# A change to a kernel

A Trainium2 kernel in raw Bass. Each change is traced through the code before it is run; then its result is given, and at the end why.

## The inputs

From the reference program:

~~~python
D_MODEL = 1024
BATCH = 1
SEQ = 512
DEPTH = 1
N_META = 16
BLOCK = 128
WINDOW = 128
HEAD_DIM = 64
A_HEADS = D_MODEL // 256
A_V_DIM = 2 * HEAD_DIM
A_WIDTH = A_HEADS * A_V_DIM
B_HEADS = D_MODEL // 128
B_KV_HEADS = max(1, B_HEADS // 4)
B_GROUP = B_HEADS // B_KV_HEADS
B_WIDTH = B_HEADS * HEAD_DIM
D_FF = -(-8 * D_MODEL // (3 * 256)) * 256
EPS = 1e-6
QA_W = A_HEADS * 2 * HEAD_DIM
KA_W = A_HEADS * 2 * HEAD_DIM
VA_W = A_WIDTH
QB_W = B_WIDTH
KB_W = B_KV_HEADS * HEAD_DIM
VB_W = B_KV_HEADS * HEAD_DIM
GATE_W = D_MODEL
PROJ_W = QA_W + KA_W + VA_W + QB_W + KB_W + VB_W + 2 * GATE_W
DEPTH_2 = 2
N_A_LAYERS = (DEPTH_2 + 1) // 2
N_C_LAYERS = DEPTH_2 // 2
D_FF_2 = 4 * D_MODEL
NEG = -1e30
CONV_WIDTH = D_MODEL // 2
CONV_GROUPS = 8
CONV_K = 3
MLA_HEADS = 8
MLA_NOPE = 64
MLA_ROPE = 32
MLA_V = 64
MLA_KV_RANK = 256
MLA_Q_RANK = 3 * MLA_KV_RANK
ROPE_THETA = 10000.0
MLA_Q_BLOCK = 128
A_IN = 3 * CONV_WIDTH + MLA_Q_RANK + MLA_KV_RANK + MLA_ROPE
NSA_HEADS = 16
def setup_inputs(seed=0):
    out = dict(first_inputs(seed))
    for name, value in second_inputs(seed + 1).items():
        if name != "x":
            out[name + "_2"] = value
    return out
def setup_inputs(seed=0):
    import zlib
    import numpy as np
    out = dict(_drawn_inputs(seed))
    spreads = {}
    factors = {'subln_gain': 3.862,
     'sink_logits': 8.0,
     'a_q_norm_2': 8.0,
     'a_kv_norm_2': 4.289,
     'c_cmp_pe_k_2': 8.0}
    for name, (base, spread) in spreads.items():
        noise = np.random.default_rng([zlib.crc32(name.encode()), seed]).standard_normal(out[name].shape)
        drawn = base * np.exp(spread * noise) if base else spread * noise
        out[name] = __import__('jax').numpy.asarray(drawn.astype(out[name].dtype))
    for name, factor in factors.items():
        out[name] = (out[name] * factor).astype(out[name].dtype)
    return out
~~~

## The kernel

This version passes the check below. Parts that the changes do not touch are left out, as marked.

~~~python
from collections import defaultdict
from contextlib import ExitStack
import numpy as np
import concourse.bass as bass
from concourse import mybir
from concourse.alu_op_type import AluOpType as ALU
ACT = mybir.ActivationFunctionType
AX = mybir.AxisListType
F32 = mybir.dt.float32
F16 = mybir.dt.float16
BF16 = mybir.dt.bfloat16
P = 128
T = 512
NQ = T // P
M = 16
TM = T + M
D = 1024
KD = D // P
HD = 64
# ... lines 20 to 23 left out
EPS = 1e-6
WS = 64.0
NEG = -1e30
NCMP = 31
NCP = 32
# ... lines 29 to 36 left out
LEAD = 4
LEADS = ("qa", "ffgu", "cv", "up0", "kvc", "up1")
SIX = ("ffgu", "cv", "up0", "up1")
# ... lines 40 to 42 left out
        self.name, self.kind, self.n, self.k, self.width, self.o0, self.tau0 = name, kind, n, k, width, o0, tau0
    def tile(self, j, k):
        if self.name in LEADS and j < LEAD:
            return self.tau0 + k * LEAD + j
        return self.tau0 + (j * self.k + k if self.kind == "T" else k * self.width)
class Plan:
    def __init__(self):
        self.st, self.order = {}, []
        self.o = self.tau = self.ms = 0
        self.out_ms, self.unit_ms, self.out_tau, self.marks = [], {}, [], set()
        for name, kind, n, k, width in STAGES:
# ... lines 54 to 66 left out
            else:
                for t in range(n):
                    for kk in range(k):
                        tau = self.tau + kk * width
                        last = kk == k - 1
# ... lines 72 to 83 left out
        self.bank, self.before = [], []
        turn, last = 0, {}
# ... lines 86 to 124 left out
STAGES = (
# ... lines 126 to 129 left out
    + [("wo", "T", KD, KD, 1), ("ffgu", "T", 2 * KFF1, KD, 1), ("ffd", "T", KD, KFF1, 1),
# ... lines 131 to 136 left out
       ("cwo", "T", KD, KD, 1), ("up1", "T", KFF2, KD, 1), ("dn1", "T", KD, KFF2, 1)]
)
RHS = [("x0", 8), ("qa", 4), ("qb", 4), ("ka", 4), ("kb", 1), ("ya", 4), ("yb", 4), ("mrg", 8), ("x1", 8), ("ff", KFF1), ("xb", 8), ("conv", 4),
       ("ckv", 2), ("cq", 6), ("kr", 1), ("kn", 4), ("qr", 2), ("qn", 4), ("ymla", 4), ("p1", 8), ("h0", KFF2), ("p2", 8), ("z", 4), ("pe", 1),
       ("ks", 2), ("kw", 2), ("hid", 2), ("q2", 8), ("ynsa", 8), ("p3", 8), ("h1", KFF2)]
SRC = [("mrg", 8), ("ff", KFF1), ("xb", 8), ("conv", 4), ("p1", 8), ("h0", KFF2), ("p2", 8), ("hid", 2),
       ("p3", 8), ("h1", KFF2), ("out", 8)]
# ... lines 144 to 150 stand in the diff
BAND = (((0, 0, 0, 2 * P), (3, 2 * P, 2 * P, 2 * P)), ((1, 0, 0, 3 * P),), ((2, 0, P, 3 * P),))
class Kind:
    def __init__(self, name, tiles, branches, pre, nat, keys, extra, rhs):
        self.name, self.tiles, self.branches, self.pre = name, tiles, branches, pre
        self.nat, self.keys, self.extra, self.rhs = nat, keys, extra, rhs
# ... lines 156 to 164 left out
        self.last = half == 1 and b == kind.branches - 1
# ... lines 166 to 221 left out
        return t if t is not None and t.kind.name in ("diff", "win") else None
# ... lines 223 to 240 left out
        last = {}
# ... lines 242 to 250 left out
        for _, _, c in r.pre:
# ... lines 252 to 323 left out
    for _ in range(3):
# ... lines 325 to 365 left out
CONSTANTS, KEEP_TO = const_columns()
# ... lines 367 to 378 left out
def build_program(nc, x_in, stream, consts, params, aux, out):
    ctx = ExitStack()
    with ctx:
        def sb(name, shape, dt=F32):
            return ctx.enter_context(nc.sbuf_tensor(name, shape, dt))
        def sem(name):
            return ctx.enter_context(nc.semaphore(name))
# ... lines 386 to 388 left out
        X = sb("X", [P, KD, TM])
        xx = sb("xx", [P, KD, 2, TM], F16)
        xx32 = xx[:, :, :, :].rearrange("p a b c -> p (a b c)").bitcast(F32).rearrange("p (a b) -> p a b", a=KD)
        xa = [xx[:, :, 0, :], xx[:, :, 1, :]]
        sq = sb("sq", [P, 2, TM])
        acc = sb("acc", [P, TM])
        rs = sb("rs", [P, TM])
        rn = sb("rn", [P, NQ + 1])
        rt = sb("rt", [P, 2, NQ + 1])
        diag = sb("diag", [P, TM])
        rsq = sb("rsq", [P, T])
        rnk = sb("rnk", [P, NQ])
        tmp = sb("tmp", [P, 4, T])
        src = sb("src", [P, 2, T])
        ident = sb("ident", [P, P])
# ... lines 404 to 409 left out
        ones = sb("ones", [P, P])
# ... lines 411 to 429 left out
        ARENA = 20800
# ... lines 431 to 464 left out
        ya4, _ = view(qd0, [4, 2, T], F16)
        yb4, _ = view(qw0, [4, 2, T], F16)
        ya_, yb_ = ([a[:, :, x, :] for x in range(2)] for a in (ya4, yb4))
        mg, at = pair(0, [KD, T])
        ffh, at = pair(0, [KFF2, T])
        stage_c, _ = view(ARENA - KEEP_TO, [KEEP_TO])
        cos, at = view(0, [T])
        sin, at = view(at, [T])
        mx, at = pair(at, [KD, T])
# ... lines 474 to 478 left out
        vpad, _ = view(at, [2 + T])
# ... lines 480 to 495 left out
        cbias_t, _ = view(at, [4, T])
# ... lines 497 to 502 left out
        m_att, _ = view(6080, [8, T])
# ... lines 504 to 550 left out
        pT = ctx.enter_context(nc.psum_tensor("pT", [P, 2, 512], F32))
        pO = ctx.enter_context(nc.psum_tensor("pO", [P, 2, 512], F32))
# ... lines 553 to 561 left out
        mm_done = sem("mm_done")
        evicted = sem("evicted")
        computed = sem("computed")
        rhs_hi = sem("rhs_hi")
        rhs_ready = sem("rhs_ready")
        squared = sem("squared")
        sq_summed = sem("sq_summed")
        norm_mm = sem("norm_mm")
        mean_ready = sem("mean_ready")
        rstd_ready = sem("rstd_ready")
        diag_ready = sem("diag_ready")
        norm_wide = sem("norm_wide")
        rs_ready = sem("rs_ready")
        dve_chain = sem("dve_chain")
# ... lines 576 to 614 left out
        S = PL.st
        def pcol(name, k=0, n=1):
            a = PARAM[name][0]
            return par[:, a + k:a + k + n]
        def out_bank(o):
            b = PL.bank[o]
            return pS[:, b, :] if b < 4 else (pT, pO)[b - 4][:, 0, :]
        def pe_bank(c):
            return (pO, pT)[c][:, 1, 0:1]
        def rope_bank(n):
            return (pT, pO, pT)[n][:, 0, :]
        def nat_bank(c):
            return ring_bank(NAT_BANK[c])
        def ring_bank(b):
# ... lines 629 to 634 stand in the diff
        @block.gpsimd
        def _(pool):
            pool.wait_ge(basics_ready, 1)
            def norm_power(name, meta=False):
                pool.wait_ge(mean_ready, NORM[name] + 1)
                if meta:
                    pool.tensor_tensor(rt[0:M, 1, NQ:NQ + 1], rt[0:M, 0, NQ:NQ + 1], half_neg[0:M, 0:1], ALU.pow)
                pool.tensor_tensor(rt[:, 1, 0:NQ], rt[:, 0, 0:NQ], half_neg[:, 0:NQ], ALU.pow).then_inc(rstd_ready, 1)
# ... lines 643 to 664 left out
            pool.wait_ge(mm_done, PL.out_ms[S["ffd"].o0 + KD - 1])
            pool.wait_ge(rstd_ready, NORM["xb"] + 1)
# ... lines 667 to 681 left out
        def _(pe):
            unit = [-1]
            def weights(tau, n=1):
                u = tau // TPU
                if u != unit[0]:
                    pe.wait_ge(lo_split, u + 1)
                    unit[0] = u
                a = (tau % TPU) * P
                return w_hi[:, u % WR, a:a + n * P], w_lo[:, u % WR, a:a + n * P]
# ... lines 691 to 701 stand in the diff
                    wh, wl = weights(tau)
                    ah, al = rhs(0, k), rhs(1, k)
                    f, l = k == 0, k == s.k - 1
                    if meta is not None:
                        mps, mr = meta
                        pe.matmul(mps, wh, mr(0, k), start=f, stop=False)
                        pe.matmul(mps, wh, mr(1, k), start=False, stop=False)
                        pe.matmul(mps, wl, mr(0, k), start=False, stop=l)
                    pe.matmul(ps, wh, ah, start=f, stop=False)
                    pe.matmul(ps, wh, al, start=False, stop=False)
                    mm = pe.matmul(ps, wl, ah, start=False, stop=l)
                    if (tau, 0) in PL.marks:
                        mm.then_inc(mm_done, 1)
            def out_N(s, lhs, meta=None):
                w = s.width * P
                for t in range(NQ):
# ... lines 718 to 720 left out
                    for k in range(s.k):
                        tau = s.tile(0, k)
                        wh, wl = weights(tau, s.width)
# ... lines 724 to 730 left out
                        mm = pe.matmul(ps, lhs(1, k)[:, a], wh, start=False, stop=l)
                        if (tau, t) in PL.marks:
                            mm.then_inc(mm_done, 1)
            def of(a):
                return lambda q, k: a[q][:, k, 0:T]
            xr = of(xa)
# ... lines 737 to 759 stand in the diff
                    pe.matmul(pO[0:M, 1, 4:5], acc[:, T:TM], ones[:, 0:1], start=True, stop=True)
                for t in range(NQ):
# ... lines 762 to 774 stand in the diff
                    pe.wait_ge(nat_exped, last[1])
                elif last is not None:
                    pe.wait_ge(lse_rows, last[1])
            def extra_scores(kind, n, c):
                ring_free("nat", c)
                ps = nat_bank(c)
                for tile in range(2 * KINDS[kind].tiles):
                    for qi in (range(NQ) if kind != "nsa" else (n,)):
# ... lines 783 to 789 left out
                        mm = pe.matmul(ps[:, at:at + w], q2[:, qs], k2[:, k0:k0 + w], start=False, stop=True)
                mm.then_inc(nat_scored, 1)
            def nat_scores(t, i):
# ... lines 793 to 797 left out
                for qi, c0, k0, n in t.nat[i]:
# ... lines 799 to 802 left out
                    if t.kind.name == "win":
                        b0 = P - qi * P + k0
                        mm = pe.matmul(ps[:, c0:c0 + n], sident[:, 4 * t.half + t.j, :], near[:, b0:b0 + n], start=False, stop=True)
                    elif t.kind.name == "diff":
                        mm = pe.matmul(ps[:, d:d + P], sident[:, 2 * t.j + 1, :], near[:, P:2 * P], start=False, stop=True)
                    else:
                        mm = pe.matmul(ps[:, d:d + P], identb[:, :], causal[:, :], start=False, stop=True)
                mm.then_inc(nat_scored, 1)
            def key_scores(t, i):
# ... lines 812 to 817 left out
                if i == len(t.keys):
                    k0, w = (KC0, NCP) if t.kind.name == "nsa" else (KM0, KM0)
                    for half in range(2):
                        blk = 2 * (t.j % 2) + half if t.kind.name == "nsa" else half
                        at = k0 - w * blk
                        for x, (q, k) in enumerate(extra_passes(t.kind.name, 2 * t.j + half)):
                            mm = pe.matmul(ps, k[:, at:at + P], q, start=half == 0 and x == 0, stop=half == 1 and x == 1)
                    mm.then_inc(key_scored, 1)
                    return
                for kb, c0, q0, n in t.keys[i]:
# ... lines 828 to 831 left out
                    if t.kind.name == "win":
                        b0 = P - kb * P + q0
                        mm = pe.matmul(ps[:, c0:c0 + n], sident[:, 4 * t.half + t.j, :], near[:, b0:b0 + n], start=False, stop=True)
                    elif t.kind.name == "diff":
                        mm = pe.matmul(ps[:, d:d + P], sident[:, 2 * t.j + 1, :], near[:, P:2 * P], start=False, stop=True)
                    else:
                        mm = pe.matmul(ps[:, d:d + P], causal[:, :], identb[:, :], start=False, stop=True)
# ... lines 839 to 861 left out
            def turn_lse(t):
# ... lines 863 to 869 left out
                for qi in range(NQ):
                    mm = pe.transpose(t16[:, qi * P:(qi + 1) * P], lse_cols[:, qi, :], identh[:, :])
# ... lines 872 to 908 left out
            pe.wait_ge(rs_ready, 1)
# ... lines 910 to 913 left out
            pe.wait_ge(evicted, S["qb"].o0 + 2)
            out_N(S["vb"], full, meta=pO[0:M, 0, 0:P])
            pe.wait_ge(tables_ready, 1)
            pe.wait_ge(evicted, S["vb"].o0 + NQ)
# ... lines 918 to 921 left out
            for n in range(KD):
# ... lines 923 to 926 left out
                out_T(S[f"mrg_a{n}"], 0, of(ya_))
                out_T(S[f"mrg_b{n}"], 0, of(yb_))
            for j in range(KD):
                out_T(S["wo"], j, of(mg), rhs_wait=None if j else PL.r["mrg"])
            lead(S["ffgu"], "x1", "ffgu")
# ... lines 932 to 939 stand in the diff
            for j in range(2):
                out_T(S["ckv"], j, xr)
            out_T(S["kr"], 0, xr)
            norm_sum("ckv")
            out_T(S["cq"], 0, xr)
            norm_spread("ckv")
            def rope(n, o):
                pe.wait_ge(evicted, o + 1)
# ... lines 948 to 961 left out
            out_T(S["qr"], 0, of(cqs), rhs_wait=PL.r["cq"])
# ... lines 963 to 965 left out
            rope(2, S["qr"].o0 + 1)
            for j in range(4):
                out_T(S["qn"], j, of(cqs))
            pe.wait_ge(zeroed, ZERO_MLA)
            pe.wait_ge(rope_laid, 16 * 12)
            pe.wait_ge(evicted, S["qn"].o0 + 1)
# ... lines 972 to 986 stand in the diff
                out_T(S["kw"], j, xr)
            pe.wait_ge(rhs_ready, PL.r["ks"])
            for c, name in enumerate(("ck1", "cv1")):
                s = S[name]
                bank_free(s.o0)
                ps = out_bank(s.o0)[:, 0:2 * NCMP].rearrange("p (a n) -> p a n", a=2)
                bs = pe_bank(c)
                for k in range(CL):
                    tau = s.tile(0, k)
                    wh, wl = weights(tau)
# ... lines 997 to 1004 left out
                    mm = pe.matmul(ps, wl, rh, start=False, stop=l)
                    if (tau, 0) in PL.marks:
                        mm.then_inc(mm_done, 1)
# ... lines 1008 to 1010 left out
            out_T(S["ck2"], 0, lambda q, k: hid[q][:, 0, 0:2 * NCMP], n_cols=2 * NCMP, rhs_wait=PL.r["hid"])
# ... lines 1012 to 1014 left out
            wh, wl = weights(s.tau0)
            for a in range(2):
# ... lines 1017 to 1020 left out
                mm = pe.matmul(ps, hh, wl, start=False, stop=True)
            mm.then_inc(mm_done, 1)
            out_N(S["gt"], full)
            pe.wait_ge(evicted, S["gt"].o0 + NQ)
            pe.wait_ge(rhs_ready, PL.r["q2"] + 8)
            pe.wait_ge(aux_loaded, 16 * 10)
# ... lines 1027 to 1034 stand in the diff
            n_hi = [0]
            stop = [S["mrg_ga0"].tau0]
            def split_hi(tau_last, look=LOOK + 1, most=WR):
                need, most = tau_last // TPU + 1, n_hi[0] + most
                while n_hi[0] < min(max(need, min(need + look, stop[0] // TPU)), max(need, most)):
                    u = n_hi[0]
                    act.wait_ge(raw_loaded[u % RAW], 16 * (u // RAW + 1))
                    if u >= WR:
                        act.wait_ge(mm_done, PL.unit_ms[u - WR])
                    act.activation(w_hi[:, u % WR, :], w_raw[:, u % RAW, :], ACT.Copy, scale=WS).then_inc(hi_split, 1)
                    n_hi[0] += 1
            def out_of(s, j=0):
                split_hi(PL.out_tau[s.o0 + j], most=splits(s, j))
            def hi(r, dst, a, scale=1.0):
                act.activation(dst, a, ACT.Identity, scale=scale).then_inc(rhs_hi, 1)
            def hi_parts(name, dst):
                for n, (a, j) in enumerate(dst):
# ... lines 1052 to 1061 stand in the diff
                to = rs if to is None else to
                if meta:
                    act.activation(to[:, T:TM], pO[:, 1, 8:8 + M], ACT.Copy, scale=f)
                act.activation(to[:, 0:T], pT[:, 1, :], ACT.Copy, scale=f).then_inc(rs_ready, 1)
            def head_parts(name, j, dst):
                out_of(S[name], j)
                act.wait_ge(evicted, S[name].o0 + j + 1)
                for half in range(2):
                    rows = head_rows(half)
                    ins = act.activation(dst(half)[rows], src[rows, j % 2, :], ACT.Identity)
                ins.then_inc(rhs_hi, 1)
# ... lines 1073 to 1075 left out
            def nat_exp(c):
                t, i = CHUNKS[c]
                act.wait_ge(nat_maxed, c + 1)
                for qi, c0, k0, n in t.nat[i]:
                    a = nat_bank(c)[:, c0:c0 + n]
                    x = 4 * t.b + qi
                    ins = act.activation(a, a, ACT.Exp, bias=stat(st_max, t)[:, x:x + 1], accum_out=stat(st_sum, t)[:, x:x + 1])
                ins.then_inc(nat_exped, 1)
            def key_exp(t, i):
# ... lines 1085 to 1088 left out
                else:
                    act.wait_ge(key_scored, u + 1)
                    a = pS[:, u % 3, :]
                    if i < len(t.keys):
                        _, c0, _, n = t.keys[i][-1]
# ... lines 1094 to 1195 left out
            for n in range(KD):
                for c, name in enumerate(("ga", "gb")):
                    s = S[f"mrg_{name}{n}"]
                    out_of(s)
                    act.wait_ge(evicted, s.o0 + 1)
                    act.activation(tmp[:, c, :], tmp[:, c, :], ACT.Tanh, scale=0.5).then_inc(act_out, 1)
                out_of(S[f"mrg_a{n}"])
                out_of(S[f"mrg_b{n}"])
                act.wait_ge(computed, PL.s["mrg"] + n + 1)
                hi(PL.r["mrg"] + n, mg[0][:, n, :], src[:, n % 2, :], 0.5 / WS)
            for n in range(KD):
                out_of(S["wo"], n)
                act.wait_ge(evicted, S["wo"].o0 + n + 1)
# ... lines 1209 to 1211 left out
            for n in range(KFF1):
                out_of(S["ffgu"], 2 * n)
                act.wait_ge(evicted, S["ffgu"].o0 + 2 * n + 1)
                act.activation(tmp[:, 1, :], tmp[:, 0, :], ACT.Tanh, scale=0.5).then_inc(act_out, 1)
                out_of(S["ffgu"], 2 * n + 1)
                act.wait_ge(computed, PL.s["ff"] + n + 1)
                hi(PL.r["ff"] + n, ffh[0][:, n, :], src[:, n % 2, :])
            for n in range(KD):
# ... lines 1220 to 1226 stand in the diff
                square(PL.q["xb"] + n, X[:, n, 0:T])
            norm_copy("xb")
            for n in range(4):
                for j in range(3):
                    out_of(S["cv"], 3 * n + j)
                act.wait_ge(computed, PL.s["conv"] + n + 1)
                hi(PL.r["conv"] + n, mx[0][:, n, :], src[:, n % 2, :])
            for name, n_, dst in (("ckv", 2, cks), ("cq", 6, cqs)):
                for n in range(n_):
                    out_of(S[name], n)
                    act.wait_ge(evicted, S[name].o0 + n + 1)
# ... lines 1238 to 1256 left out
                act.wait_ge(rope_done, 2 + j)
                hi(PL.r["qr"] + j, qrp[0][:, j, :], qr[:, j, :])
            for j in range(4):
                head_parts("qn", j, lambda half: qm[:, 0, 2 * j + half, :])
# ... lines 1261 to 1271 stand in the diff
                    act.wait_ge(computed, PL.s[p_name] + n + 1)
                    hi(PL.r[p_name] + n, xa[0][:, n, 0:T], X[:, n, 0:T], pcol(g_in, n))
                    square(PL.q[p_name] + n, X[:, n, 0:T])
            def mlp(lay, p_in, h):
                norm_copy(p_in)
                for n in range(KFF2):
                    out_of(S[f"up{lay}"], n)
                    act.wait_ge(computed, PL.s[h] + n + 1)
# ... lines 1280 to 1284 left out
            for j in range(4):
                out_of(S["kvc"], j)
                act.wait_ge(evicted, S["kvc"].o0 + j + 1)
# ... lines 1288 to 1293 left out
            for c, name in enumerate(("ck1", "cv1")):
                out_of(S[name], 0)
                act.wait_ge(tanh_in, 1 + c + 1)
                act.activation(tmp[:, 2, 0:2 * NCMP], tmp[:, 2, 0:2 * NCMP], ACT.Tanh,
                               scale=0.7978845608028654).then_inc(act_out, 1)
                act.wait_ge(computed, PL.s["hid"] + c + 1)
# ... lines 1300 to 1318 left out
        def _(dve):
            n_lo = [0]
            stop = [S["mrg_ga0"].tau0]
            chain = [0]
            last_lo = [0]
            def formed(s, j):
                split_lo(PL.out_tau[s.o0 + j], look=0)
                dve.wait_ge(mm_done, PL.out_ms[s.o0 + j])
            def link(ins):
                chain[0] += 1
                return ins.then_inc(dve_chain, 1)
            def sync():
                dve.wait_ge(dve_chain, chain[0])
# ... lines 1332 to 1339 left out
            def out_of(s, j=0):
                o = s.o0 + j
                split_lo(PL.out_tau[o], most=splits(s, j))
                dve.wait_ge(mm_done, PL.out_ms[o])
                return out_bank(o)
            def lo(r, dst, a, h, scale=1.0):
                last_lo[0] = r + 1
                dve.wait_ge(rhs_hi, r + 1)
                dve.scalar_tensor_tensor(out=dst, in0=a, scalar=scale, in1=h, op0=ALU.mult,
                                         op1=ALU.subtract).then_inc(rhs_ready, 1)
            def add_square(name, k, n=T):
# ... lines 1351 to 1360 stand in the diff
                    link(dve.tensor_scalar(rt[0:M, 0, NQ:NQ + 1], pO[0:M, 1, 4:5], 1.0 / n, EPS, ALU.mult, ALU.add))
                dve.tensor_scalar(rt[:, 0, 0:NQ], pO[:, 1, 0:NQ], 1.0 / n, EPS, ALU.mult, ALU.add).then_inc(mean_ready, 1)
# ... lines 1363 to 1368 stand in the diff
                if meta:
                    link(dve.tensor_scalar(rn[0:M, NQ:NQ + 1], rt[0:M, 1, NQ:NQ + 1], 1.0 / WS, None, ALU.mult))
# ... lines 1371 to 1377 stand in the diff
                norm_done(name)
            def evict(s, j, dst, r=rs):
                ps = out_of(s, j)
                dve.tensor_tensor(dst, ps, r[:, 0:T], ALU.mult).then_inc(evicted, 1)
            def evict_scaled(s, j, dst, f, r=rs):
                ps = out_of(s, j)
                dve.scalar_tensor_tensor(out=dst, in0=ps, scalar=f, in1=r[:, 0:T], op0=ALU.mult,
                                         op1=ALU.mult).then_inc(evicted, 1)
            def evict_N(s, t, dst, w, rcol):
                ps = out_of(s, t)
                dve.tensor_scalar(dst, ps[:, 0:w], rcol, None, ALU.mult).then_inc(evicted, 1)
            def parts_of(name, dst, f=1.0, rcol=None, r=rs):
                s, r0 = S[name], PL.r[name]
                for n in range(len(dst) + 1):
                    if n < len(dst):
# ... lines 1393 to 1398 left out
                        if rcol is not None:
                            ins = dve.tensor_scalar(to, ps[:, 0:w], rcol[:, n:n + 1], None, ALU.mult)
                        elif f != 1.0:
                            ins = dve.scalar_tensor_tensor(out=to, in0=ps, scalar=f, in1=r[:, 0:T], op0=ALU.mult,
                                                           op1=ALU.mult)
                        else:
                            ins = dve.tensor_tensor(to, ps, r[:, 0:T], ALU.mult)
                        ins.then_inc(evicted, 1)
# ... lines 1407 to 1415 left out
            def head_lo(r, hi_, lo_, again, j):
                dve.wait_ge(rhs_hi, r + 1)
                last_lo[0] = r + 1
                for half in range(2):
                    rows = head_rows(half)
                    ins = dve.tensor_tensor(lo_(half), src[rows, j % 2, :], hi_(half)[rows], ALU.subtract)
                for half in range(2):
                    if again is not None:
                        ins = dve.tensor_copy(again(half), hi_(half)[head_rows(half)])
# ... lines 1425 to 1631 left out
            link(dve.tensor_copy(ident[:, :], stage_c[:, CONST["ident"][0]:CONST["ident"][1]]))
# ... lines 1633 to 1636 left out
            dve.tensor_copy(identb[:, :], table("ident"))
            dve.tensor_copy(identh[:, :], table("ident"))
# ... lines 1639 to 1641 left out
                dve.tensor_scalar(sident[:, h, :], table("ident"), 2.0 ** -(h + 1), None, ALU.mult)
# ... lines 1643 to 1697 left out
            for n in range(KD):
                for c, name in enumerate(("ga", "gb")):
                    evict(S[f"mrg_{name}{n}"], 0, tmp[:, c, :])
                for c, name in enumerate(("a", "b")):
# ... lines 1702 to 1704 left out
                    dve.scalar_tensor_tensor(out=tmp[:, 2 + c, :], in0=tmp[:, c, :], scalar=1.0, in1=ps, op0=ALU.add,
                                             op1=ALU.mult).then_inc(evicted, 1)
                moved(s, 0)
                dve.tensor_tensor(src[:, n % 2, :], tmp[:, 2, :], tmp[:, 3, :], ALU.add).then_inc(computed, 1)
                lo(PL.r["mrg"] + n, mg[1][:, n, :], src[:, n % 2, :], mg[0][:, n, :], 0.5 / WS)
            def residual(s, n, f):
                ps = out_of(s, n)
                dve.scalar_tensor_tensor(out=X[:, n, 0:T], in0=ps, scalar=f, in1=X[:, n, 0:T], op0=ALU.mult,
                                         op1=ALU.add).then_inc(evicted, 1)
# ... lines 1714 to 1721 left out
            for n in range(KFF1):
                evict(s, 2 * n, tmp[:, 0, :])
                evict(s, 2 * n + 1, tmp[:, 2, :])
                dve.wait_ge(act_out, 17 + n + 1)
                link(dve.scalar_tensor_tensor(out=tmp[:, 3, :], in0=tmp[:, 1, :], scalar=1.0, in1=tmp[:, 0, :],
                                              op0=ALU.add, op1=ALU.mult))
                sync()
                dve.tensor_tensor(src[:, n % 2, :], tmp[:, 3, :], tmp[:, 2, :], ALU.mult).then_inc(computed, 1)
                lo(PL.r["ff"] + n, ffh[1][:, n, :], src[:, n % 2, :], ffh[0][:, n, :])
# ... lines 1731 to 1743 stand in the diff
            norm("xb")
            link(dve.memset(vpad[:, 0:2], 0.0))
            s = S["cv"]
            for n in range(4):
# ... lines 1748 to 1760 left out
                dve.tensor_tensor(src[:, n % 2, :], tmp[:, 2, :], tmp[:, 0, :], ALU.mult).then_inc(computed, 1)
                lo(PL.r["conv"] + n, mx[1][:, n, :], src[:, n % 2, :], mx[0][:, n, :])
            def latent(name, n, dst):
                evict(S[name], n, src[:, n % 2, :])
                if name == "cq" and n == 0:
                    dve.wait_ge(norm_mm, NORM["ckv"] + 1)
                add_square(name, n)
                lo(PL.r[name] + n, dst[1][:, n, :], src[:, n % 2, :], dst[0][:, n, :], pcol("g_" + name, n))
            def rope(n):
# ... lines 1770 to 1776 left out
                dve.tensor_tensor(a, tmp[:, 0, :], tmp[:, 1, :], ALU.add).then_inc(rope_done, 1)
# ... lines 1778 to 1793 left out
            for t in range(NQ):
                ps = out_of(S["vm"], t).rearrange("p (j a d) -> p j a d", j=4, a=2)
                for half in range(2):
                    ins = dve.tensor_scalar(vzm[:, t, :, 2 * half * HD:(2 * half + 1) * HD], ps[:, :, half, :], rnk[:, t:t + 1], None,
                                            ALU.mult)
                ins.then_inc(evicted, 1)
            for j in range(2):
                moved(S["qr"], j)
                rope(1 + j)
                lo(PL.r["qr"] + j, qrp[1][:, j, :], qr[:, j, :], qrp[0][:, j, :])
            head_parts("qn", 4, lambda j, half: qm[:, 0, 2 * j + half, :], lambda j, half: qm[head_rows(half), 1, 2 * j + half, :],
# ... lines 1805 to 1826 stand in the diff
                for n in range(KFF2 + 1):
                    if n < KFF2:
                        evict(s, n, tmp[:, n % 2, :])
                        moved(s, n)
                        dve.scalar_tensor_tensor(out=src[:, n % 2, :], in0=tmp[:, n % 2, :], scalar=0.0,
                                                 in1=tmp[:, n % 2, :], op0=ALU.max, op1=ALU.mult).then_inc(computed, 1)
# ... lines 1833 to 1849 left out
            for c, name in enumerate(("ck1", "cv1")):
# ... lines 1851 to 1853 left out
                dve.tensor_scalar(tmp[:, 0, 0:nc2], ps[:, 0:nc2], 1.0 / WS, cst[:, c:c + 1], ALU.mult,
                                  ALU.add).then_inc(evicted, 1)
# ... lines 1856 to 1869 left out
            for t in range(NQ):
                ps = out_of(S["vv"], t).rearrange("p (c d) -> p c d", d=2 * HD)
                for half in range(2):
                    to = vz[:, t, :, :].rearrange("p b (g d) -> p (b g) d", g=2)[:, :, 2 * HD * half:2 * HD * half + HD]
                    ins = dve.tensor_scalar(to, ps[:, :, HD * half:HD * (half + 1)], rn[:, t:t + 1], None, ALU.mult)
# ... lines 1875 to 1885 left out
            for g in range(4):
                rows = head_rows(g % 2)
                link(dve.tensor_copy(kc1[aux_part(g % 2), g, kcs], kc1[rows, g, kcs]))
                ins = dve.tensor_tensor(kc2[rows, g, kcs], tmp[rows, 0, g // 2 * NCMP:(g // 2 + 1) * NCMP], kc1[rows, g, kcs],
# ... lines 1890 to 1894 left out
            for gp in range(2):
                for blk in range(4):
                    g = 2 * gp + blk % 2
                    ins = dve.tensor_scalar(vcz[blk * NCP:blk * NCP + NCMP, 2 * gp + blk // 2, blk % 2 * HD:(blk % 2 + 1) * HD],
# ... lines 1899 to 1989 left out
        cols = slice(n * P, (n + 1) * P)
# ... lines 1991 to 2021 left out
    cwo = i["c_w_out_2"][0].reshape(16, HD, D)
    s["cwo"] = np.concatenate([cwo[nsa_head(j, half)] for j in range(N_YC) for half in range(2)], 0)
    for lay in range(2):
# ... lines 2025 to 2049 left out
    for lay in range(2):
# ... lines 2051 to 2053 left out
def kernel(**inputs):
# ... lines 2055 to 2061 left out
    args = [nc.dram_tensor(n, a.shape, F32 if a.dtype == np.float32 else F16, kind="ExternalInput").ap()
            for n, a in arrays.items()]
    args.append(nc.dram_tensor("out_t", (P, KD, T), F32, kind="ExternalOutput").ap())
# ... lines 2065 to 2068 left out
~~~

## The check

Each version is built for the chip and then run in the instruction-level simulator with its race detector on. The run must end, and the outputs must be finite and agree with the reference within bounds. A version can fail by a data race, a semaphore race, a deadlock, NaN or inf, wrong values, a read of memory that it has not written, or a refusal by the build. The simulator fills memory that was never written with NaN and refuses most reads of bytes that still belong to an earlier tile. The race detector takes semaphore waits and drains, with what follows from them, as order. Queue order serves between TensorE's matmuls and transposes, except in the row-tile case below; on another engine it does not order a compute instruction's write after an earlier compute instruction's read, whatever the distance. It also counts as data races, when nothing orders them, two engines on one PSUM bank and 32-partition quadrant, reads included; two matmuls from different row tiles of one tiling mode into one bank and quadrant; and two Pool instructions in which different Q7 cores both read or both write the same 16 partitions, the cores being counted from each operand's start partition. A wait on an engine's compute instruction covers its earlier compute instructions. Most reads of SBUF or PSUM bytes last written under another tensor's name are refused, padding included.

## Change 1, to the kernel above

~~~diff
--- before.py
+++ after.py
@@ -144,7 +144,20 @@
 SQUARES = [("x0", 8), ("x1", 8), ("x2", 8), ("xb", 8), ("ckv", 2), ("cq", 6), ("ma", 8), ("p1", 8),
            ("mb", 8), ("p2", 8), ("mc", 8), ("p3", 8), ("md", 8)]
 NORM = {n: i for i, (n, _) in enumerate(SQUARES)}
+DIRECT = ("x2", "ma", "mb", "mc", "md")
+LAGGED = ("p1", "p2", "p3")
+COPIED = {n: i for i, n in enumerate(n for n, _ in SQUARES if n not in DIRECT)}
 PL = Plan()
+def square_slots():
+    slot, freed, last = [], [], {}
+    for name, n in SQUARES:
+        for k in range(n):
+            x = k % (4 if name in LAGGED else 2)
+            freed.append(last.get(x, 0))
+            last[x] = len(slot) + 1
+            slot.append(x)
+    return slot, freed
+SQ_SLOT, SQ_FREED = square_slots()
 CAUSAL_NAT = (((3, 0, 0, 4 * P),), ((2, 0, 0, 3 * P), (0, 3 * P, 0, P)), ((1, 0, 0, 2 * P),))
 CAUSAL_KEYS = (((0, 0, 0, 4 * P),), ((1, 0, P, 3 * P), (3, 3 * P, 3 * P, P)), ((2, 0, 2 * P, 2 * P),))
 FULL = tuple(((n, 0, 0, T),) for n in range(NQ))
@@ -629,6 +642,9 @@
             return pT[:, b - 1, :] if b else pS[:, 3, :]
         def y_bank(y):
             return pO[:, y % 2, :]
+        def square_at(q, n=T):
+            x = SQ_SLOT[q]
+            return sq[:, x, 0:n] if x < 2 else tmp[:, x, 0:n]
         def m_view(m, n):
             return m_att[:, n, :] if m == "mc" else xx32[:, n, 0:T]
         block = ctx.enter_context(nc.Block())
@@ -691,11 +707,13 @@
             def bank_free(o):
                 if PL.before[o] >= 0:
                     pe.wait_ge(evicted, PL.before[o] + 1)
-            def out_T(s, j, rhs, n_cols=T, meta=None, rhs_wait=None):
+            def out_T(s, j, rhs, n_cols=T, meta=None, rhs_wait=None, inside=None):
                 o = s.o0 + j
                 bank_free(o)
                 ps = out_bank(o)[:, 0:n_cols]
                 for k in range(s.k):
+                    if inside is not None and k == s.k - 4:
+                        inside()
                     if rhs_wait is not None:
                         pe.wait_ge(rhs_ready, rhs_wait + k + 1)
                     tau = s.tile(j, k)
@@ -737,23 +755,32 @@
             def lead(s, name, then):
                 r = PL.r[name]
                 for k in range(s.k):
-                    pe.wait_ge(rhs_ready, r + k + 1)
+                    pe.wait_ge(rhs_hi, r + k + 1)
                     for j in range(LEAD):
                         o = s.o0 + j
                         if k == 0:
                             bank_free(o)
-                        tau = s.tile(j, k)
-                        wh, wl = weights(tau)
+                        wh, wl = weights(s.tile(j, k))
                         ps = out_bank(o)
                         pe.matmul(ps, wh, xa[0][:, k, 0:T], start=k == 0, stop=False)
                         pe.matmul(ps, wl, xa[0][:, k, 0:T], start=False, stop=False)
-                        mm = pe.matmul(ps, wh, xa[1][:, k, 0:T], start=False, stop=k == s.k - 1)
+                    pe.wait_ge(rhs_ready, r + k + 1)
+                    for j in range(LEAD):
+                        tau = s.tile(j, k)
+                        wh, wl = weights(tau)
+                        mm = pe.matmul(out_bank(s.o0 + j), wh, xa[1][:, k, 0:T], start=False, stop=k == s.k - 1)
                         if (tau, 0) in PL.marks:
                             mm.then_inc(mm_done, 1)
-                norm_sum(name, name == "x0")
-                out_T(S[then], (LEAD if then in SIX else 0), xr)
-                norm_spread(name, name == "x0")
-                out_T(S[then], (LEAD if then in SIX else 0) + 1, xr)
+                j = LEAD if then in SIX else 0
+                if name in LAGGED:
+                    out_T(S[then], j, xr)
+                    norm_sum(name)
+                    out_T(S[then], j + 1, xr, inside=lambda: norm_spread(name))
+                else:
+                    norm_sum(name, name == "x0")
+                    out_T(S[then], j, xr)
+                    norm_spread(name, name == "x0")
+                    out_T(S[then], j + 1, xr)
             def norm_sum(name, meta=False):
                 pe.wait_ge(sq_summed, PL.q[name] + dict(SQUARES)[name])
                 if meta:
@@ -762,13 +789,27 @@
                     mm = pe.matmul(pO[:, 1, t:t + 1], acc[:, t * P:(t + 1) * P], ones[:, 0:1], start=True, stop=True)
                 mm.then_inc(norm_mm, 1)
             def norm_spread(name, meta=False):
-                pe.wait_ge(diag_ready, NORM[name] + 1)
+                pe.wait_ge(diag_ready, 2 * NORM[name] + 2)
                 if meta:
                     pe.matmul(pO[:, 1, 8:8 + M], ones[0:M, :], diag[0:M, T:TM], start=True, stop=True)
                 pe.matmul(pT[:, 1, :], ones[:, :], diag[:, 0:T], start=True, stop=True).then_inc(norm_wide, 1)
-            def norm(name, meta=False):
-                norm_sum(name, meta)
-                norm_spread(name, meta)
+            def early_sum(name):
+                pe.wait_ge(sq_summed, PL.q[name] + KD - 1)
+                for t in range(NQ):
+                    pe.matmul(pO[:, 1, t:t + 1], acc[:, t * P:(t + 1) * P], ones[:, 0:1], start=t == 0, stop=False,
+                              skip_group_check=True)
+            def direct_norm(name):
+                q = PL.q[name] + KD - 1
+                pe.wait_ge(squared, q + 1)
+                for t in range(NQ):
+                    mm = pe.matmul(pO[:, 1, t:t + 1], square_at(q)[:, t * P:(t + 1) * P], ones[:, 0:1], start=False, stop=True,
+                                   skip_group_check=True)
+                mm.then_inc(norm_mm, 1)
+                for x in range(2):
+                    cols = slice(2 * x * P, 2 * (x + 1) * P)
+                    pe.wait_ge(diag_ready, 2 * NORM[name] + x + 1)
+                    mm = pe.matmul(pT[:, 1, cols], ones[:, :], diag[:, cols], start=True, stop=True)
+                mm.then_inc(norm_wide, 1)
             def ring_free(which, key):
                 last = RING_FREE[which, key]
                 if last is not None and last[0] == "nat":
@@ -932,8 +973,9 @@
             for j in range(LEAD + 2, 2 * KFF1):
                 out_T(S["ffgu"], j, xr)
             for j in range(KD):
-                out_T(S["ffd"], j, of(ffh), rhs_wait=None if j else PL.r["ff"])
-            norm("x2")
+                out_T(S["ffd"], j, of(ffh), rhs_wait=None if j else PL.r["ff"],
+                      inside=None if j < KD - 1 else lambda: early_sum("x2"))
+            direct_norm("x2")
             lead(S["cv"], "xb", "cv")
             for j in range(LEAD + 2, 12):
                 out_T(S["cv"], j, xr)
@@ -972,15 +1014,16 @@
             attention(RUNS["mla"])
             pe.wait_ge(rhs_ready, PL.r["p1"])
             for j in range(KD):
-                out_T(S["awo"], j, of(mx))
-            norm("ma")
+                out_T(S["awo"], j, of(mx), inside=None if j < KD - 1 else lambda: early_sum("ma"))
+            direct_norm("ma")
             def mlp(lay, p_in, h, m):
                 lead(S[f"up{lay}"], p_in, f"up{lay}")
                 for j in range(LEAD + 2, KFF2):
                     out_T(S[f"up{lay}"], j, xr)
                 for j in range(KD):
-                    out_T(S[f"dn{lay}"], j, of(ffh), rhs_wait=None if j else PL.r[h])
-                norm(m)
+                    out_T(S[f"dn{lay}"], j, of(ffh), rhs_wait=None if j else PL.r[h],
+                          inside=None if j < KD - 1 else lambda: early_sum(m))
+                direct_norm(m)
             mlp(0, "p1", "h0", "mb")
             lead(S["kvc"], "p2", "ks")
             for j in range(2):
@@ -1027,8 +1070,8 @@
             attention(RUNS["nsa"])
             pe.wait_ge(rhs_ready, PL.r["p3"])
             for j in range(KD):
-                out_T(S["cwo"], j, xr)
-            norm("mc")
+                out_T(S["cwo"], j, xr, inside=None if j < KD - 1 else lambda: early_sum("mc"))
+            direct_norm("mc")
             mlp(1, "p3", "h1", "md")
         @block.scalar
         def _(act):
@@ -1052,10 +1095,10 @@
                     out_of(S[name], n)
                     act.wait_ge(evicted, S[name].o0 + n + 1)
                     hi(PL.r[name] + n, a[0][:, j, :], src[:, n % 2, 0:a[0].shape[2]])
-            def square(q, a, n=T):
-                if q >= 2:
-                    act.wait_ge(sq_summed, q - 1)
-                act.activation(sq[:, q % 2, 0:n], a, ACT.Square).then_inc(squared, 1)
+            def square(q, a, n=T, scale=1.0):
+                if SQ_FREED[q]:
+                    act.wait_ge(sq_summed, SQ_FREED[q])
+                act.activation(square_at(q, n), a, ACT.Square, scale=scale).then_inc(squared, 1)
             def norm_copy(name, after_mm=True, meta=False, to=None):
                 act.wait_ge(norm_wide, NORM[name] + 1)
                 f = 1.0 / WS if after_mm else 1.0
@@ -1220,7 +1263,6 @@
                 out_of(S["ffd"], n)
                 act.wait_ge(evicted, S["ffd"].o0 + n + 1)
                 square(PL.q["x2"] + n, X[:, n, 0:T])
-            norm_copy("x2", after_mm=False)
             for n in range(KD):
                 act.wait_ge(computed, PL.s["xb"] + n + 1)
                 hi(PL.r["xb"] + n, xa[0][:, n, 0:T], X[:, n, 0:T], pcol("g_pre0", n))
@@ -1261,11 +1303,14 @@
             act.preload_act_table_set("natural_log_exp_and_others")
             attention(RUNS["mla"], {"mla": [mx[0][:, 4:8, :], mx[1][:, 4:8, :]]}, S["awo"].tau0, S["cwo"].tau0)
             def post_norm(s, m, g_in=None, p_name=None):
-                for n in range(KD):
+                for n in range(KD - 1):
                     out_of(s, n)
                     act.wait_ge(evicted, s.o0 + n + 1)
                     square(PL.q[m] + n, m_view(m, n))
-                norm_copy(m, after_mm=False)
+                o = s.o0 + KD - 1
+                out_of(s, KD - 1)
+                act.wait_ge(mm_done, PL.out_ms[o])
+                square(PL.q[m] + KD - 1, out_bank(o), scale=1.0 / WS)
                 if p_name is None:
                     return
                 for n in range(KD):
@@ -1351,10 +1396,10 @@
                 q = PL.q[name] + k
                 dve.wait_ge(squared, q + 1)
                 if k == 0:
-                    dve.tensor_copy(acc[:, 0:n], sq[:, q % 2, 0:n]).then_inc(sq_summed, 1)
+                    dve.tensor_copy(acc[:, 0:n], square_at(q, n)).then_inc(sq_summed, 1)
                 else:
                     dve.wait_ge(sq_summed, q)
-                    dve.tensor_tensor(acc[:, 0:n], acc[:, 0:n], sq[:, q % 2, 0:n], ALU.add).then_inc(sq_summed, 1)
+                    dve.tensor_tensor(acc[:, 0:n], acc[:, 0:n], square_at(q, n), ALU.add).then_inc(sq_summed, 1)
             def norm_rstd(name, n=D, meta=False, to=None):
                 dve.wait_ge(norm_mm, NORM[name] + 1)
                 if meta:
@@ -1363,6 +1408,8 @@
                 dve.wait_ge(rstd_ready, NORM[name] + 1)
                 for t in range(NQ):
                     ins = dve.tensor_scalar(diag[:, t * P:(t + 1) * P], ident[:, :], rt[:, 1, t:t + 1], None, ALU.mult)
+                    if t == 1:
+                        ins.then_inc(diag_ready, 1)
                 if meta:
                     ins = dve.tensor_scalar(diag[0:M, T:TM], ident[0:M, 0:M], rt[0:M, 1, NQ:NQ + 1], None, ALU.mult)
                 ins.then_inc(diag_ready, 1)
@@ -1371,7 +1418,19 @@
                 if to is not None:
                     link(dve.tensor_scalar(to[:, 0:NQ], rt[:, 1, 0:NQ], 1.0 / WS, None, ALU.mult))
             def norm_done(name):
-                dve.wait_ge(rs_ready, NORM[name] + 1)
+                dve.wait_ge(rs_ready, COPIED[name] + 1)
+                sync()
+            def direct_norm(name, meanwhile=None):
+                dve.wait_ge(norm_mm, NORM[name] + 1)
+                dve.tensor_scalar(rt[:, 0, 0:NQ], pO[:, 1, 0:NQ], 1.0 / D, EPS, ALU.mult, ALU.add).then_inc(mean_ready, 1)
+                if meanwhile is not None:
+                    meanwhile()
+                dve.wait_ge(rstd_ready, NORM[name] + 1)
+                for t in range(NQ):
+                    ins = dve.tensor_scalar(diag[:, t * P:(t + 1) * P], ident[:, :], rt[:, 1, t:t + 1], None, ALU.mult)
+                    ins.then_inc(diag_ready if t % 2 else dve_chain if t else sq_summed, 1)
+                chain[0] += 1
+                dve.wait_ge(norm_wide, NORM[name] + 1)
                 sync()
             def norm(name, **kw):
                 norm_rstd(name, **kw)
@@ -1731,13 +1790,13 @@
             for n in range(KD + 1):
                 if n < KD:
                     residual(S["ffd"], n, 0.5 / WS)
-                if n:
+                if 0 < n < KD:
                     add_square("x2", n - 1)
-            norm("x2")
+            direct_norm("x2")
             for n in range(KD + 1):
                 if n < KD:
                     dve.scalar_tensor_tensor(out=X[:, n, 0:T], in0=X[:, n, 0:T], scalar=pcol("g_fin", n),
-                                             in1=rs[:, 0:T], op0=ALU.mult, op1=ALU.mult).then_inc(computed, 1)
+                                             in1=pT[:, 1, :], op0=ALU.mult, op1=ALU.mult).then_inc(computed, 1)
                 if n:
                     lo(PL.r["xb"] + n - 1, xa[1][:, n - 1, 0:T], X[:, n - 1, 0:T], xa[0][:, n - 1, 0:T], pcol("g_pre0", n - 1))
                     add_square("xb", n - 1)
@@ -1805,22 +1864,32 @@
                        None, MLA_SCALE)
             attention(RUNS["mla"], {"mla": [mx[0][:, 4:8, :], mx[1][:, 4:8, :]]}, S["awo"].tau0, S["cwo"].tau0)
             def post_norm(s, m, g_post, next_, g_in=None):
-                for n in range(KD + 1):
-                    if n < KD:
-                        ps = out_of(s, n)
-                        dve.tensor_scalar(m_view(m, n), ps, 1.0 / WS, None, ALU.mult).then_inc(evicted, 1)
+                def taken(n):
+                    dve.tensor_scalar(m_view(m, n), out_bank(s.o0 + n), 1.0 / WS, None, ALU.mult).then_inc(evicted, 1)
+                def last_taken():
+                    dve.wait_ge(squared, PL.q[m] + KD)
+                    taken(KD - 1)
+                for n in range(KD - 1):
+                    out_of(s, n)
+                    taken(n)
                     if n:
                         add_square(m, n - 1)
-                norm(m)
+                add_square(m, KD - 2)
+                out_of(s, KD - 1)
+                direct_norm(m, last_taken)
                 for n in range(KD + 1):
                     if n < KD:
                         link(dve.scalar_tensor_tensor(out=tmp[:, n % 2, :], in0=m_view(m, n), scalar=pcol(g_post, n),
-                                                      in1=rs[:, 0:T], op0=ALU.mult, op1=ALU.mult))
+                                                      in1=pT[:, 1, :], op0=ALU.mult, op1=ALU.mult))
+                    if n and g_in is not None:
+                        lo(PL.r[next_] + n - 1, xa[1][:, n - 1, 0:T], X[:, n - 1, 0:T], xa[0][:, n - 1, 0:T], pcol(g_in, n - 1))
+                    if n < KD:
                         sync()
                         dve.tensor_tensor(X[:, n, 0:T], X[:, n, 0:T], tmp[:, n % 2, :], ALU.add).then_inc(computed, 1)
-                    if n and g_in is not None:
-                        lo(PL.r[next_] + n - 1, xa[1][:, n - 1, 0:T], X[:, n - 1, 0:T], xa[0][:, n - 1, 0:T], pcol(g_in, n - 1))
-                        add_square(next_, n - 1)
+                    if g_in is not None and 3 <= n < KD - 1:
+                        add_square(next_, n - 3)
+                for n in range(KD - 4, KD if g_in is not None else 0):
+                    add_square(next_, n)
             def mlp(lay, p_in, h, m):
                 norm(p_in)
                 s = S[f"up{lay}"]
~~~

### Trace

1. Hunks in order.
- Constants: `DIRECT`, `LAGGED`, `COPIED`, and tables `SQ_SLOT`, `SQ_FREED`.
- `square_at`: slots 0 and 1 in `sq`, slots 2 and 3 in `tmp`.
- `out_T`: an `inside` callback at k = s.k-4.
- `lead`: the high operand waits on `rhs_hi`, the low on `rhs_ready`; p1, p2, p3 reorder `norm_sum` and `norm_spread`.
- PE: `norm_spread` waits two `diag_ready` per norm; `early_sum` and `direct_norm` use pO bank 1 and pT bank 1.
- PE call sites x2, ma, mb, mc, md.
- ACT: `square` slots, no copy for x2 and m norms, last square from PSUM.
- DVE: `add_square`, `diag_ready`, `norm_done`, `direct_norm`, x2 and `post_norm` loops, pT as operand.

2. Is `square_slots` consistent with the old counting? For x0, k=0,1 have freed 0; k=2 gives last[0]=1, the old q-1=1. All lists before p1 have even length, so k%2 equals q%2. In p1, slots run 0,1,2,3,0,1,2,3; k=4 waits for p1 k=0's sum, k=6 for k=2's. mb k=0 takes slot 0, last used by p1 k=4. p2 k=2 waits on p1 k=6. Every reuse names its last reader.

3. Does `sq_summed` keep its count when one add is dropped? x2 adds for n=1..7, that is k=0..6: seven. `post_norm` adds k=0..5 in the loop and then KD-2=6: seven. In DVE `direct_norm`, t=0 increments `sq_summed`, the eighth. t=1 and t=3 give `diag_ready`, t=2 gives `dve_chain`, matched by `chain[0] += 1`. Slot 1 of k=7 is read by PE; its reuse at p1 k=1 waits for that eighth count, and the diag instruction follows `dve.wait_ge(norm_mm, ...)`, which follows the PE read.

4. Other counters. Ordinary norms increment `diag_ready` at t=1 and on the last instruction: two. `norm_wide`, `norm_mm` and `mean_ready` get one per norm on both paths. `rs_ready` now rises for x0, x1, xb, ckv, cq, p1, p2, p3; `COPIED` numbers these 0 to 7. PE's visible `wait_ge(rs_ready, 1)` still means x0.

5. PSUM written bits in pO bank 1. `early_sum` has start only at t=0: the Trainium skill's PSUM page says `first_mm` clears the bits of the whole bank in the quadrants written, not its data. Columns 1..3 then overwrite on clear bits, and all four bits are set. `direct_norm` has start=False, so each column adds the k=7 square. Between them come four k of the last output, in banks pS 0..3, pT 0 or pO 0, never pO 1. Earlier attention users of pO 1 precede DVE's seventh add, for which `early_sum` waits; ACT's earlier reads come before its squares, on which those adds wait.

6. pT bank 1. Two start=True matmuls cover columns 0..255 and 256..511; the second clears bits but not data. The first starts at `diag_ready` 2N+1, while DVE writes diag columns 256..511: different bytes. DVE then reads pT 1 as `in1`, with in0 in SBUF, so only one PSUM tensor input. Meanwhile PE runs `lead` in the output banks. pT 1 is rewritten only in `norm_spread`, after diags queued behind all those reads. The scale matches: the removed x2 and m copies had factor 1.

7. The last output's bank. ACT reads it after `mm_done` with scale 1/WS, so the square equals that of ps/WS. `last_taken` waits `squared` PL.q[m]+KD before reading the same bank, so the two reads do not meet. `evicted` rises only there, so PE cannot refill the bank early. The later read of `m_view(m, 7)` is covered: `norm_wide` follows `diag_ready` from t=3, behind that DVE write.

8. Does `early_sum` close a circle? PE at output 7 needs the sum of k=6: DVE's eviction of output 6, ACT's square 6, DVE's add. `add_square(m, KD - 2)` stands before `out_of(s, KD - 1)`, so DVE does not wait for output 7 first. ACT's `out_of(s, 6)` may wait on `unit_ms[u - WR]`; whether that unit reaches into output 7's last tiles depends on WR, LOOK, TPU and `splits`, which are left out. No fault is shown.

9. `lead` order. k=0: hi matmuls for j=0..3, start=True on each bank's first, then lo for j=0..3. k=7: stop and the mark stay on the xa[1] matmul, in rising tau, so `mm_done` values hold. `rhs_hi` and `rhs_ready` share index r, as `lo` waits `rhs_hi, r + 1`. Re-calling `weights` may step back a unit; its wait is already met, and the unit's mark is not yet given, so it is not overwritten.

10. Lagged leads. `bank_free` for output j+1 now precedes `norm_spread`. Outputs are four of the lead plus two, six banks. For up0 and up1 these are one stage. For p2 they are kvc 0..3, ks 0, ks 1. The x0 case, where `vb` waits `evicted, S["qb"].o0 + 2` before taking pO 0, fits a sixth bank for the sixth output; the planner lines are left out. PE also needs weights for 40 tiles plus four of output j+1 before DVE leaves `norm`, formerly 40. DVE splits nothing there in printed lines, so look-ahead must cover 44. Its size is not printed. This is the weakest point.

11. `post_norm` loop on DVE, p1. n=0: stt 0, sync, add 0. n=1: stt 1, `lo` 0 (waits hi 0, hence computed 1), sync, add 1. n=3: add_square k=0. n=6: k=3. n=8: `lo` 7; then k=4..7. ACT's square 4, before hi 5, needs sum k=0, given at n=3; square 6, before hi 7, needs k=2, given at n=5, ahead of `lo` 7 at n=8. No circle. Is tmp[0] overwritten at n=2 while add 0 reads it? `lo` 0 at n=1 waited for add 0. For md, with no `lo`, sync at n=1 waits for stt 1, queued behind add 0.

12. tmp slots 2 and 3. The loop itself writes tmp 0 and 1 only. Earlier DVE users precede `computed`, for which ACT waits. After p2, the ck1 writes of tmp 2 follow the norm, hence both sums. `acc` is overwritten by a k=0 copy only after DVE waited `norm_mm`, behind PE's reads.

13. Weighing. Every counter, slot and bank that can be traced closes. The riskiest new access is ACT's PSUM read of the last output beside DVE's, closed by `dve.wait_ge(squared, PL.q[m] + KD)`. What remains is a possible hang from unprinted weight look-ahead or bank turns. A pass is expected.

Verdict before the run: it passes the check (chance of passing: 74 in 100).

### Result

The version deadlocked.

~~~text
DeadlockException: Deadlock detected!
simulate(): machine quiescent with 43 timeline(s) still parked — deadlock:
  core 0 I-13081: parked on SemWait { wait: SyncWait { sync_type: semaphore, id: 115, ant_name: Some("evicted"), wait_mode: sem_ge_imm, wait_value: Some(113), wait_reg: None }, receive_overhead_ns: 4 }
  core 0 I-16614: parked on SemWait { wait: SyncWait { sync_type: semaphore, id: 114, ant_name: Some("mm_done"), wait_mode: sem_ge_imm, wait_value: Some(142), wait_reg: None }, receive_overhead_ns: 7 }
  core 0 I-19286: parked on SemWait { wait: SyncWait { sync_type: semaphore, id: 114, ant_name: Some("mm_done"), wait_mode: sem_ge_imm, wait_value: Some(142), wait_reg: None }, receive_overhead_ns: 0 }
  core 0 I-4385: parked on SemWait { wait: SyncWait { sync_type: semaphore, id: 120, ant_name: Some("sq_summed"), wait_mode: sem_ge_imm, wait_value: Some(23), wait_reg: None }, receive_overhead_ns: 29 }
[cut]
~~~

## Trying a fix

Step 8 checked only `post_norm` for the circle its first sentence describes. In the x2 loop, `residual(S["ffd"], 7, ...)` stands before `add_square("x2", 6)`. PE fits `sq_summed` 23, which is 8 + 8 + 7, in `early_sum`; DVE fits `mm_done` 142, ACT `evicted` 113. The message names no engines and is cut. The sum must precede the last `residual`.

~~~diff
--- before.py
+++ after.py
@@ -1788,8 +1788,9 @@
                 dve.tensor_tensor(src[:, n % 2, :], tmp[:, 3, :], tmp[:, 2, :], ALU.mult).then_inc(computed, 1)
                 lo(PL.r["ff"] + n, ffh[1][:, n, :], src[:, n % 2, :], ffh[0][:, n, :])
-            for n in range(KD + 1):
-                if n < KD:
-                    residual(S["ffd"], n, 0.5 / WS)
-                if 0 < n < KD:
+            for n in range(KD):
+                if n == KD - 1:
+                    add_square("x2", n - 1)
+                residual(S["ffd"], n, 0.5 / WS)
+                if 0 < n < KD - 1:
                     add_square("x2", n - 1)
             direct_norm("x2")
~~~

The sum of k=6 now needs only ACT's square of output 6, so `early_sum` is released and output 7 can finish. There are still seven adds, and `direct_norm` supplies the eighth count. The moved add delays the look-ahead weight splits that `out_of` makes before the wait for output 7, which that add does not need. The larger risk is a later hang that this one hid: the lagged leads need four more weight tiles before `norm_spread`, and the look-ahead is not printed. Chance of passing: 77 in 100.

The patched version passed the check.

The pass confirms the circle and that nothing it hid fails the check; the patched version was not run on a chip. The patch cures the fault: the seventh add no longer stands behind the wait that needs it. It gives up only the old chance of `residual` 7 ahead of that add, and keeps seven adds and the early sum. `post_norm` already had the safe order, so no other printed place needs mending.

## Why change 1 failed

The rule comes from the code: a wait put inside an output's accumulation may not need an increment that the other engine issues only after its own wait for that output. Before the change `norm("x2")` stood after all of `ffd`, so output 7 finished whatever DVE had summed. A chip would hang as well: the Trainium skill's page on debugging hangs names an unsatisfiable set of semaphore waits as a cause.

The trace in hindsight. Step 8 asked the right question, but answered it only for `post_norm`, quoting `add_square(m, KD - 2)` before `out_of(s, KD - 1)`. The x2 call site was left unchecked.

Step 3 counted seven adds for x2, and the count is right, but it did not place the seventh against the wait for output 7.

Step 3 also names the wrong reuse for x2. The eighth square's slot 1 is taken next by xb at k = 1, not by p1; p1 is right for ma. `SQ_FREED` covers both.

Step 13 placed the remaining hang risk in weight look-ahead and bank turns. The patched version keeps those and ran to the end.

To carry over. When a wait is put inside an output's accumulation, check at every call site that the other engine issues the awaited increment before its own wait for that output. A matching total of increments does not show this.
